# Chunk order and product scheme of the Fox layer's input projection: v chunks first, all q chunks through the seven-product path

A Trainium2 kernel in raw Bass, reviewed for correctness before it was run.

## The reference

~~~python
import math
import jax, jax.numpy as jnp
from jax import lax
import numpy as np
D_MODEL = 1024
BATCH = 1
SEQ = 512
DEPTH = 2
HEAD_DIM = 64
N_TOK_HEADS = 12
TOK_W = N_TOK_HEADS * HEAD_DIM
N_MEM_HEADS = 4
MEM_W = N_MEM_HEADS * HEAD_DIM
MIX_W = TOK_W + MEM_W
N_MEM = 256
Q_BLOCK = 128
DECAY_LORA = 64
AAA_LORA = 64
GATE_LORA = 128
RWKV_SHIFT_W = 3 * TOK_W + DECAY_LORA + AAA_LORA + GATE_LORA
RWKV_IN_W = RWKV_SHIFT_W + MEM_W
FOX_IN_W = 4 * TOK_W + N_TOK_HEADS + MEM_W
N_EXPERTS = 64
TOP_K = 6
D_EXPERT = 256
D_SHARED = 256
ROUTED_SCALE = 2.5
EXPERT_BLOCK = 128
N_FOX_LAYERS = (DEPTH + 1) // 2
N_RWKV_LAYERS = DEPTH // 2
DEEPNORM_ALPHA = (2 * DEPTH) ** 0.25
DEEPNORM_BETA = (8 * DEPTH) ** -0.25
LN_EPS = 1e-5
GN_EPS = 64e-5
kernel_name = 'hybrid_fox_rwkv7_memxattn_moe_deepnorm'
def layer_norm(x, g, b):
    xf = x.astype(jnp.float32)
    mu = jnp.mean(xf, axis=-1, keepdims=True)
    var = jnp.mean(jnp.square(xf - mu), axis=-1, keepdims=True)
    return ((xf - mu) * lax.rsqrt(var + LN_EPS) * g + b).astype(x.dtype)
def token_shift(h):
    return jnp.pad(h[:, :-1], ((0, 0), (1, 0), (0, 0)))
def split_heads(t, n_heads):
    return t.reshape(t.shape[0], t.shape[1], n_heads, HEAD_DIM)
def memory_cross_attention(q_mem, k_mem, v_mem):
    B_, S_, _ = q_mem.shape
    q = split_heads(q_mem, N_MEM_HEADS)
    s = jnp.einsum('bshd,bmhd->bhsm', q, k_mem).astype(jnp.float32) * (HEAD_DIM ** -0.5)
    p = jax.nn.softmax(s, axis=-1).astype(v_mem.dtype)
    return jnp.einsum('bhsm,bmhd->bshd', p, v_mem).reshape(B_, S_, MEM_W)
def forgetting_attention(q, k, v, c):
    cT = jnp.swapaxes(c, 1, 2)
    scale = HEAD_DIM ** -0.5
    n_blocks = q.shape[1] // Q_BLOCK
    outs = []
    for blk in range(n_blocks):
        q0 = blk * Q_BLOCK
        q1 = q0 + Q_BLOCK
        s = jnp.einsum('bqhd,bkhd->bhqk', q[:, q0:q1], k[:, :q1]).astype(jnp.float32) * scale
        s = s + cT[:, :, q0:q1, None] - cT[:, :, None, :q1]
        causal = jnp.arange(q1)[None, :] <= jnp.arange(q0, q1)[:, None]
        s = jnp.where(causal, s, -jnp.inf)
        p = jax.nn.softmax(s, axis=-1).astype(v.dtype)
        outs.append(jnp.einsum('bhqk,bkhd->bqhd', p, v[:, :q1]))
    return jnp.concatenate(outs, axis=1)
def fox_mix(x, w_in, b_f):
    h = x @ w_in
    q, k, v, og, fl, q_mem = jnp.split(
        h, [TOK_W, 2 * TOK_W, 3 * TOK_W, 4 * TOK_W, 4 * TOK_W + N_TOK_HEADS], axis=-1)
    log_f = jax.nn.log_sigmoid((fl + b_f).astype(jnp.float32))
    c = jnp.cumsum(log_f, axis=1)
    o = forgetting_attention(split_heads(q, N_TOK_HEADS), split_heads(k, N_TOK_HEADS),
                             split_heads(v, N_TOK_HEADS), c)
    tok = o.reshape(x.shape[0], x.shape[1], TOK_W) * jax.nn.sigmoid(og)
    return tok.astype(x.dtype), q_mem
def wkv7_scan(r, w, k, v, a, b):
    B_, S_, H_, N_ = r.shape
    def step(state, inp):
        r_t, w_t, k_t, v_t, a_t, b_t = inp
        sa = jnp.einsum('bhij,bhj->bhi', state, a_t)
        state = (state * w_t[:, :, None, :] + sa[..., None] * b_t[:, :, None, :]
                 + v_t[..., None] * k_t[:, :, None, :])
        return state, jnp.einsum('bhij,bhj->bhi', state, r_t)
    xs = tuple(jnp.moveaxis(t, 1, 0) for t in (r, w, k, v, a, b))
    state0 = jnp.zeros((B_, H_, N_, N_), jnp.float32)
    _, y = lax.scan(step, state0, xs)
    return jnp.moveaxis(y, 0, 1)
def rwkv7_mix(x, w_in, mu, w0, w2, a0, a2, g2, k_k, k_a, r_k, lnx_g, lnx_b):
    B_, S_, _ = x.shape
    h = x @ w_in
    hs = h[..., :RWKV_SHIFT_W].astype(jnp.float32)
    hs = hs + mu * (token_shift(hs) - hs)
    r, k, v, wd, ad, gd = jnp.split(
        hs, [TOK_W, 2 * TOK_W, 3 * TOK_W, 3 * TOK_W + DECAY_LORA, 3 * TOK_W + DECAY_LORA + AAA_LORA], axis=-1)
    q_mem = h[..., RWKV_SHIFT_W:]
    w = -jax.nn.softplus(-(w0 + jnp.tanh(wd) @ w2)) - 0.5
    decay = jnp.exp(-jnp.exp(w))
    a = jax.nn.sigmoid(a0 + ad @ a2)
    g = jax.nn.sigmoid(gd) @ g2
    kk = split_heads(k * k_k, N_TOK_HEADS)
    kk = kk / jnp.maximum(jnp.sqrt(jnp.sum(kk * kk, axis=-1, keepdims=True)), 1e-12)
    k = k * (1.0 + (a - 1.0) * k_a)
    rh = split_heads(r, N_TOK_HEADS)
    kh = split_heads(k, N_TOK_HEADS)
    vh = split_heads(v, N_TOK_HEADS)
    ah = split_heads(a, N_TOK_HEADS)
    y = wkv7_scan(rh, split_heads(decay, N_TOK_HEADS), kh, vh, -kk, kk * ah)
    m = jnp.mean(y, axis=-1, keepdims=True)
    var = jnp.mean(jnp.square(y - m), axis=-1, keepdims=True)
    y = ((y - m) * lax.rsqrt(var + GN_EPS)).reshape(B_, S_, TOK_W) * lnx_g + lnx_b
    y = split_heads(y, N_TOK_HEADS) + jnp.sum(rh * kh * r_k, axis=-1, keepdims=True) * vh
    tok = y.reshape(B_, S_, TOK_W) * g
    return tok.astype(x.dtype), q_mem
def moe_ffn(x2, w_router, router_bias, w_gate, w_up, w_down, w_sh_gate, w_sh_up, w_sh_down):
    T = x2.shape[0]
    TK = T * TOP_K
    scores = jax.nn.sigmoid((x2 @ w_router).astype(jnp.float32))
    _, idx = lax.top_k(scores + router_bias.astype(jnp.float32), TOP_K)
    gate = jnp.take_along_axis(scores, idx, axis=1)
    gate = gate / jnp.sum(gate, axis=-1, keepdims=True) * ROUTED_SCALE
    e = idx.reshape(-1)
    tok = jnp.arange(TK, dtype=jnp.int32) // TOP_K
    gflat = gate.reshape(-1)
    counts = jnp.bincount(e, length=N_EXPERTS)
    padded = (counts + EXPERT_BLOCK - 1) // EXPERT_BLOCK * EXPERT_BLOCK
    ends = jnp.cumsum(padded)
    starts = ends - padded
    order = jnp.argsort(e)
    e_sorted = e[order]
    rank = jnp.arange(TK, dtype=jnp.int32) - (jnp.cumsum(counts) - counts)[e_sorted]
    dest = starts[e_sorted] + rank
    n_slots = TK + N_EXPERTS * EXPERT_BLOCK
    n_blocks = n_slots // EXPERT_BLOCK
    slot_tok = jnp.full((n_slots,), T, jnp.int32).at[dest].set(tok[order])
    slot_gate = jnp.zeros((n_slots,), jnp.float32).at[dest].set(gflat[order])
    block_exp = jnp.minimum(
        jnp.searchsorted(ends, jnp.arange(n_blocks, dtype=ends.dtype) * EXPERT_BLOCK, side='right'),
        N_EXPERTS - 1)
    x_pad = jnp.concatenate([x2, jnp.zeros((1, x2.shape[1]), x2.dtype)], axis=0)
    def body(acc, blk):
        tok_b, gate_b, eb = blk
        xb = x_pad[tok_b]
        hb = jax.nn.silu(xb @ w_gate[eb]) * (xb @ w_up[eb])
        yb = hb @ w_down[eb]
        return acc.at[tok_b].add((yb * gate_b[:, None]).astype(acc.dtype)), None
    acc, _ = lax.scan(body, jnp.zeros((T + 1, x2.shape[1]), x2.dtype),
                      (slot_tok.reshape(n_blocks, EXPERT_BLOCK),
                       slot_gate.reshape(n_blocks, EXPERT_BLOCK), block_exp))
    shared = (jax.nn.silu(x2 @ w_sh_gate) * (x2 @ w_sh_up)) @ w_sh_down
    return acc[:T] + shared
def setup_inputs(seed: int = 0) -> dict:
    key = jax.random.key(seed)
    ks = jax.random.split(key, 32)
    n = lambda k, shape: jax.random.normal(k, shape, jnp.float32)
    D = D_MODEL
    NF, NR = N_FOX_LAYERS, N_RWKV_LAYERS
    return {
        'x': n(ks[0], (BATCH, SEQ, D)),
        'mem': n(ks[1], (BATCH, N_MEM, D)),
        'mem_ln_g': 1.0 + 0.02 * n(ks[2], (D,)),
        'mem_ln_b': 0.02 * n(ks[3], (D,)),
        'w_mem_kv': n(ks[4], (D, 2 * MEM_W)) * D ** -0.5,
        'fox_w_in': n(ks[5], (NF, D, FOX_IN_W)) * D ** -0.5,
        'fox_b_f': 2.0 + 0.5 * n(ks[6], (NF, N_TOK_HEADS)),
        'rwkv_w_in': n(ks[7], (NR, D, RWKV_IN_W)) * D ** -0.5,
        'rwkv_mu': jax.random.uniform(ks[8], (NR, RWKV_SHIFT_W), jnp.float32),
        'rwkv_w0': -2.0 + 1.5 * n(ks[9], (NR, TOK_W)),
        'rwkv_w2': n(ks[10], (NR, DECAY_LORA, TOK_W)) * 0.5 * DECAY_LORA ** -0.5,
        'rwkv_a0': 0.5 * n(ks[11], (NR, TOK_W)),
        'rwkv_a2': n(ks[12], (NR, AAA_LORA, TOK_W)) * 0.5 * AAA_LORA ** -0.5,
        'rwkv_g2': n(ks[13], (NR, GATE_LORA, TOK_W)) * GATE_LORA ** -0.5,
        'rwkv_k_k': 1.0 + 0.1 * n(ks[14], (NR, TOK_W)),
        'rwkv_k_a': 1.0 + 0.1 * n(ks[15], (NR, TOK_W)),
        'rwkv_r_k': 0.1 * n(ks[16], (NR, N_TOK_HEADS, HEAD_DIM)),
        'rwkv_lnx_g': 1.0 + 0.02 * n(ks[17], (NR, TOK_W)),
        'rwkv_lnx_b': 0.02 * n(ks[18], (NR, TOK_W)),
        'w_out': n(ks[19], (DEPTH, MIX_W, D)) * MIX_W ** -0.5 * DEEPNORM_BETA,
        'ln1_g': 1.0 + 0.02 * n(ks[20], (DEPTH, D)),
        'ln1_b': 0.02 * n(ks[21], (DEPTH, D)),
        'w_router': n(ks[22], (DEPTH, D, N_EXPERTS)) * D ** -0.5,
        'router_bias': 0.01 * n(ks[23], (DEPTH, N_EXPERTS)),
        'w_exp_gate': n(ks[24], (DEPTH, N_EXPERTS, D, D_EXPERT)) * D ** -0.5,
        'w_exp_up': n(ks[25], (DEPTH, N_EXPERTS, D, D_EXPERT)) * D ** -0.5,
        'w_exp_down': n(ks[26], (DEPTH, N_EXPERTS, D_EXPERT, D)) * D_EXPERT ** -0.5 * DEEPNORM_BETA,
        'w_sh_gate': n(ks[27], (DEPTH, D, D_SHARED)) * D ** -0.5,
        'w_sh_up': n(ks[28], (DEPTH, D, D_SHARED)) * D ** -0.5,
        'w_sh_down': n(ks[29], (DEPTH, D_SHARED, D)) * D_SHARED ** -0.5 * DEEPNORM_BETA,
        'ln2_g': 1.0 + 0.02 * n(ks[30], (DEPTH, D)),
        'ln2_b': 0.02 * n(ks[31], (DEPTH, D)),
    }
def reference(x, mem, mem_ln_g, mem_ln_b, w_mem_kv, fox_w_in, fox_b_f, rwkv_w_in, rwkv_mu,
              rwkv_w0, rwkv_w2, rwkv_a0, rwkv_a2, rwkv_g2, rwkv_k_k, rwkv_k_a, rwkv_r_k,
              rwkv_lnx_g, rwkv_lnx_b, w_out, ln1_g, ln1_b, w_router, router_bias,
              w_exp_gate, w_exp_up, w_exp_down, w_sh_gate, w_sh_up, w_sh_down, ln2_g, ln2_b):
    B_, S_, D = x.shape
    kv = layer_norm(mem, mem_ln_g, mem_ln_b) @ w_mem_kv
    k_mem = split_heads(kv[..., :MEM_W], N_MEM_HEADS)
    v_mem = split_heads(kv[..., MEM_W:], N_MEM_HEADS)
    for i in range(DEPTH):
        j = i // 2
        if i % 2 == 0:
            tok, q_mem = fox_mix(x, fox_w_in[j], fox_b_f[j])
        else:
            tok, q_mem = rwkv7_mix(x, rwkv_w_in[j], rwkv_mu[j], rwkv_w0[j], rwkv_w2[j], rwkv_a0[j],
                                   rwkv_a2[j], rwkv_g2[j], rwkv_k_k[j], rwkv_k_a[j], rwkv_r_k[j],
                                   rwkv_lnx_g[j], rwkv_lnx_b[j])
        mem_out = memory_cross_attention(q_mem, k_mem, v_mem)
        mixed = jnp.concatenate([tok, mem_out.astype(tok.dtype)], axis=-1) @ w_out[i]
        x = layer_norm(DEEPNORM_ALPHA * x + mixed, ln1_g[i], ln1_b[i])
        ffn = moe_ffn(x.reshape(B_ * S_, D), w_router[i], router_bias[i], w_exp_gate[i], w_exp_up[i],
                      w_exp_down[i], w_sh_gate[i], w_sh_up[i], w_sh_down[i]).reshape(B_, S_, D)
        x = layer_norm(DEEPNORM_ALPHA * x + ffn, ln2_g[i], ln2_b[i])
    return x
_drawn_inputs = setup_inputs
def setup_inputs(seed=0):
    import zlib
    import numpy as np
    out = dict(_drawn_inputs(seed))
    spreads = {}
    factors = {'mem_ln_g': 5.24,
     'rwkv_w2': 3.202,
     'rwkv_k_k': 2.849,
     'rwkv_lnx_g': 4.712,
     'rwkv_lnx_b': 4.843}
    for name, (base, spread) in spreads.items():
        noise = np.random.default_rng([zlib.crc32(name.encode()), seed]).standard_normal(out[name].shape)
        drawn = base * np.exp(spread * noise) if base else spread * noise
        out[name] = __import__('jax').numpy.asarray(drawn.astype(out[name].dtype))
    for name, factor in factors.items():
        out[name] = (out[name] * factor).astype(out[name].dtype)
    return out
~~~

## The kernel before

This version passed the check below.

Parts that the change does not touch are left out, as marked.

~~~python
from contextlib import ExitStack
import numpy as np
import concourse.bass as bass
from concourse import mybir
F32, BF16, F16, I32, U32 = mybir.dt.float32, mybir.dt.bfloat16, mybir.dt.float16, mybir.dt.int32, mybir.dt.uint32
ALU, ACT, AX = mybir.AluOpType, mybir.ActivationFunctionType, mybir.AxisListType
P = 128
D = 1024
T = 512
NT = T // P
KD = D // P
DEPTH = 2
HD = 64
NH = 12
NMH = 4
TOKW = NH * HD
MEMW = NMH * HD
NMEM = 256
E = 64
TOPK = 6
FE = 256
SLOTS = 64
PAIRS = E // 2
LEVELS = T // SLOTS
EXTRA = LEVELS - 1
RUN = 8
MAX_PASSES = PAIRS + T * TOPK // SLOTS
NOBODY = 4096
PASS_STEPS = 2
WSLOTS = 3
PAD_PAIR = PAIRS // 2
BY_VECTOR = 2
BY_TENSOR = TOPK - BY_VECTOR
FIXED = 4
ROUNDS = 5
HALF = (PAIRS - 2) // ROUNDS // 2
ROUTED_SCALE = 2.5
ALPHA = (2 * DEPTH) ** 0.25
LN_EPS = 1e-5
BW = 32
BLOCKS = P // BW
GN_EPS = 64e-5
HALF_K = KD // 2
HALF_T = T // 2
# ... lines 45 to 56 left out
class Phase(ExitStack):
# ... lines 58 to 60 left out
    def sem(self, name):
        self.sems.append(self.nc.alloc_semaphore(name=name))
# ... lines 63 to 71 left out
def constants(K, scope):
    nc = K.nc
    def sb(name, shape, dt=F32):
        return scope.enter_context(nc.sbuf_tensor(name, shape, dt))
# ... lines 76 to 108 left out
    K.constants_made = scope.enter_context(nc.semaphore("constants_made"))
# ... lines 110 to 175 left out
class FirstPass:
    def __init__(self, K, L, scope):
        def sb(name, shape, dt):
            return scope.enter_context(K.nc.sbuf_tensor(f"first_{name}{L}", shape, dt, side="right"))
        def sem(name):
            return scope.enter_context(K.nc.semaphore(f"first_{name}{L}"))
# ... lines 182 to 188 left out
    def one_hot(self, dve):
        K = self.K
# ... lines 191 to 209 left out
    def gather(self, pool, L):
        K = self.K
# ... lines 212 to 218 left out
class SharedExpert:
    def __init__(self, K, L):
        self.room, self.gate_room = ExitStack(), ExitStack()
        scope = self.room
        self.hidden = scope.enter_context(K.nc.sbuf_tensor(f"sh_h{L}", [P, 2, T], F32, side="right"))
        self.src = K.in_["w_sh_down"][L].rearrange("(j p) d -> p j d", p=P)
        self.first = FirstPass(K, L, self.room)
        self.gate = self.gate_room.enter_context(K.nc.sbuf_tensor(f"w_shg{L}", [P, KD * FE], F32, side="right"))
        self.gate_src = K.in_["w_sh_gate"][L].rearrange("(p k) f -> p (k f)", k=KD)
        self.bias = self.gate_room.enter_context(K.nc.sbuf_tensor(f"router_bias{L}", [P, 1, E], F32, side="right"))
        self.bias_src = K.in_["router_bias"][L:L + 1, :].broadcast_to([P, E])
        self.bias_loaded = scope.enter_context(K.nc.semaphore(f"router_bias{L}_loaded"))
        self.loaded = scope.enter_context(K.nc.semaphore(f"w_shd{L}_loaded"))
        self.gate_loaded = scope.enter_context(K.nc.semaphore(f"w_shg{L}_loaded"))
# ... lines 233 to 238 left out
def routed_experts_tables(K, L, shared):
    nc, X, XT, ident = K.nc, K.X, K.XT, K.ident
    B = K.banks
    with Phase(nc) as scope:
        def sb(name, shape, dt=F32):
            return scope.enter_context(nc.sbuf_tensor(f"{name}{L}", shape, dt))
# ... lines 245 to 284 left out
        with nc.Block() as block:
# ... lines 286 to 346 left out
            def _(act):
                act.activation(negexp[:], B[2][:, 0:NT * E].rearrange("p (t e) -> p t e", t=NT), ACT.Exp, scale=-1.0).then_inc(negexp_done, 1)
                for j in range(2):
                    act.wait_ge(sh_gu, j + 1)
# ... lines 351 to 447 left out
def expert_loop(K, L, shared, out=None, next_weights=None):
    nc, B, ident = K.nc, K.banks, K.ident
    with Phase(nc) as scope:
        def sb(name, shape, dt=F32):
            return scope.enter_context(nc.sbuf_tensor(f"{name}{L}", shape, dt))
# ... lines 453 to 537 left out
        def keep_xt(eng, s, n, half):
            eng.wait_ge(x_turned, 2 * n + 1 + half)
            dst = xt_room[:, (2 + s) * D + half * 512:(2 + s) * D + half * 512 + 512]
            if half == 0:
                eng.activation(dst, B[0][:], ACT.Copy).then_inc(xt_a, 1)
            else:
                eng.tensor_copy(dst, B[1][:]).then_inc(xt_d, 1)
# ... lines 545 to 585 left out
        def keep_y(eng, s, n, half):
# ... lines 587 to 589 left out
            if half == 0:
                eng.activation(dst, B[5][:], ACT.Copy).then_inc(y_a, 1)
            else:
                eng.tensor_copy(dst, B[6][:]).then_inc(y_d, 1)
# ... lines 594 to 728 left out
class Combination:
# ... lines 730 to 786 left out
    def sums(self, dve):
        K, X, B = self.K, self.K.X, self.K.banks
# ... lines 789 to 805 left out
    def scale(self, act):
        K = self.K
        for t in range(NT):
            for j in range(BY_TENSOR):
                act.activation(self.diagonal[:, t, j, :], K.ident[:], ACT.Copy,
                               scale=K.gates[:, t, BY_VECTOR + j:BY_VECTOR + j + 1]).then_inc(self.diagonals, 1)
        for t in range(NT):
            self.ln.root(act, t)
# ... lines 814 to 817 left out
class LayerNorm:
    def __init__(self, K, scope, name, g, b, room=None):
# ... lines 820 to 823 left out
        else:
            self.g = scope.enter_context(nc.sbuf_tensor(f"{name}_g", [P, D], F32))
            self.b = scope.enter_context(nc.sbuf_tensor(f"{name}_b", [P, D], F32))
        self.stats = scope.enter_context(nc.sbuf_tensor(f"{name}_stats", [P, 2, 6], F32))
        four = scope.enter_context(nc.sbuf_tensor(f"{name}_mv", [P, 4], F32))
# ... lines 829 to 855 left out
class TileTurner:
# ... lines 857 to 870 left out
    def parts(self, t, half):
        dst = self.K.XT[:, 4 * half:4 * half + 4, t * P:(t + 1) * P]
        return dst, self.banks[2 * t + half][:].rearrange("p (q t) -> p q t", q=4)
    def copy(self, act, t):
        for half in range(2 if t < NT - 1 else 1):
            act.wait_ge(self.turned, 2 * t + half + 1)
            act.activation(*self.parts(t, half), ACT.Copy).then_inc(self.by_act, 1)
    def await_tile(self, eng, t):
        eng.wait_ge(self.by_act, min(2 * t + 2, 2 * NT - 1))
# ... lines 880 to 884 left out
class Turner:
# ... lines 886 to 905 left out
    def copy_even(self, act):
        for k in range(0, self.n_blocks, 2):
            act.wait_ge(self.turned, k + 1)
            act.activation(self.dst[:, k, :], self.K.banks[k % self.n_banks][:, 0:self.n_tiles * P], ACT.Copy).then_inc(self.by_act, 1)
    def copy_odd(self, dve):
        for k in range(1, self.n_blocks, 2):
# ... lines 912 to 918 left out
WC = 256
def fox_layer(K, L, j, make_constants):
    nc, B, arena = K.nc, K.banks, K.arena
    at = [0]
    def carve(parts, shape):
# ... lines 924 to 926 left out
        return view.rearrange("p (a b) -> p a b", a=shape[0])
    qT = carve(P, (NH // 2, T))
    kT = carve(P, (NH // 2, T))
    v = carve(P, (NT, TOKW))
    sgT = carve(P, (TOKW // P, T))
    qmT = carve(P, (NMH // 2, T))
    probT = carve(P, (2 * NT, T)).rearrange("p (e b) t -> p e b t", e=2)
    w_mem = carve(P, (KD, 2 * MEMW))
    prob = [w_mem.rearrange("p k n -> p (k n)")[:, s * T:(s + 1) * T] for s in range(4)]
    x_sums = carve(P, (3 * HALF_K, HALF_T))
    at[0] -= 3 * HALF_K * HALF_T + KD * 2 * MEMW
    room = arena[:, at[0] - NT * D:at[0]]
    NM = NMEM // P
    M = room[:, 0:NM * D].rearrange("p (t d) -> p t d", t=NM)
    MT = room[:, NM * D:NM * D + KD * NMEM].rearrange("p (k t) -> p k t", k=KD)
    w_in = K.in_["fox_w_in"][j].rearrange("(p k) n -> p k n", k=KD)
    mem_room = ExitStack()
    K.k_memT = mem_room.enter_context(nc.sbuf_tensor("k_memT", [P, NMH // 2, NMEM], F32, side="right"))
    c_parts = mem_room.enter_context(nc.sbuf_tensor("c_parts", [P, NH // 2, T], BF16, side="right"))
    K.v_mem = mem_room.enter_context(nc.sbuf_tensor("v_mem", [P, NMEM // P, MEMW], F32, side="right"))
    with Phase(nc) as scope:
        def sb(name, shape, dt=F32):
            return scope.enter_context(nc.sbuf_tensor(name, shape, dt))
        def sem(name):
            return scope.sem(f"foxin_{name}")
        NB = 3
        wc = [K.room[:, s, :].rearrange("p (k n) -> p k n", k=KD) if s < 2 else sb(f"foxw{s}", [P, KD, WC])[:] for s in range(NB)]
        wf = sb("foxwf", [P, KD, NH])
        bf = sb("foxbf", [NH, 1])
        fl = room[0:NH, NM * D:NM * D + T]
        cT = sb("foxcT", [NH, T])
        chunks = [("q", c) for c in range(3)] + [("k", c) for c in range(3)] + [("v", c) for c in range(3)] \
            + [("g", c) for c in range(3)] + [("m", 0)]
        first_col = {"q": 0, "k": TOKW, "v": 2 * TOKW, "g": 3 * TOKW, "m": 4 * TOKW + NH}
        turner = Turner(K, scope, "fox_turn", K.X[:].rearrange("p t (q k) -> p t k q", k=KD), K.XT, NT, n_banks=KD)
        x_loaded = [sem(f"x_loaded{t}") for t in range(NT)]
        loaded = [sem(f"loaded{s}") for s in range(NB)]
        loaded_f, made, kept_a, kept_d = sem("loaded_f"), sem("made"), sem("kept_a"), sem("kept_d")
        f_made, f_steps, f_act, c_kept, c_moved = (sem(n) for n in ("f_made", "f_steps", "f_act", "c_kept", "c_moved"))
        ones_row = sem("ones_row")
        part = [sb(f"fox_part{i}", [NH, T], BF16) for i in range(3)]
        ln = LayerNorm(K, scope, "mem_ln", K.in_["mem_ln_g"].rearrange("(a d) -> a d", a=1),
                       K.in_["mem_ln_b"].rearrange("(a d) -> a d", a=1))
        mem_turner = Turner(K, scope, "mem_turn", M.rearrange("p t (q k) -> p t k q", k=KD), MT, NM)
        loaded_mem, loaded_kv = sem("loaded_mem"), sem("loaded_kv")
        chunks += [("K", 0), ("V", 0)]
        MEM_AT = 8
        more_x = sb("fox_more_x", [P, 2 * HALF_K, HALF_T])
        sum_x = [x_sums[:, HALF_K * i:HALF_K * (i + 1), :] for i in range(3)] + [more_x[:, HALF_K * i:HALF_K * (i + 1), :] for i in range(2)]
        sum_w = sb("fox_sum_w", [P, 5, HALF_K, P])
        x_summed, w_summed, joins, seeded = sem("x_summed"), sem("w_summed"), sem("joins"), sem("seeded")
        seven = [n for n, (kind, c) in enumerate(chunks) if kind in "qkgm" and n >= 2]
        def made_by(n):
            return sum(7 if i in seven else 2 for i in range(n))
        def kept_by_act(n):
            return sum(i not in seven for i in range(n))
        def bank_of(n, o):
            return B[4 * (1 - n % 2) + 2 + o]
        def product_of(n, m):
            return B[4 * (1 - n % 2) + m // 2][:, HALF_T * (m % 2):HALF_T * (m % 2 + 1)]
        def x_part(k, t):
            return K.XT[:, HALF_K * k:HALF_K * (k + 1), HALF_T * t:HALF_T * (t + 1)]
        def w_part(n, o, k):
            return wc[n % NB][:, HALF_K * k:HALF_K * (k + 1), o * P:(o + 1) * P]
        with nc.Block() as block:
            @block.sync
            def _(sp):
                for t in range(NT):
                    sp.dma_start(K.X[:, t, :], K.in_["x"][0, t * P:(t + 1) * P, :]).then_inc(x_loaded[t], 16)
                sp.dma_start(wf[:], w_in[:, :, 4 * TOKW:4 * TOKW + NH]).then_inc(loaded_f, 16)
                sp.dma_start(bf[:], K.in_["fox_b_f"][j].rearrange("(h a) -> h a", a=1)).then_inc(loaded_f, 16)
                for n, (kind, c) in enumerate(chunks):
                    if n == 1:
                        sp.dma_start(M, K.in_["mem"][0].rearrange("(t p) d -> p t d", p=P)).then_inc(loaded_mem, 16)
                        ln.load(sp)
                    if n == NB:
                        sp.dma_start(w_mem, K.in_["w_mem_kv"].rearrange("(p k) n -> p k n", k=KD)).then_inc(loaded_kv, 16)
                    if kind in "KV":
                        continue
                    if n >= NB:
                        sp.wait_ge(made, made_by(n - NB + 1))
                    c0 = first_col[kind] + c * WC
                    sp.dma_start(wc[n % NB], w_in[:, :, c0:c0 + WC]).then_inc(loaded[n % NB], 16)
                sp.wait_ge(c_kept, 1)
                sp.wait_ge(ones_row, 1)
                for i in range(3):
                    for e in range(2):
                        sp.dma_start(c_parts[HD * e + i:HD * e + i + 1].rearrange("p h t -> p (h t)"), part[i][e:NH:2, :]).then_inc(c_moved, 16)
                sp.wait_ge(c_moved, 16 * 6)
            @block.gpsimd
            def _(pool):
                make_constants(pool)
                pool.memset(c_parts[:], 0.0).then_inc(ones_row, 1)
                pool.wait_ge(ones_row, 1)
                for i, n in enumerate(seven):
                    pool.wait_ge(loaded[n % NB], 16 * (n // NB + 1))
                    for q, (one, two, op) in enumerate((((1, 0), (1, 1), ALU.add), ((0, 0), (0, 1), ALU.add), ((0, 0), (1, 1), ALU.add),
                                                        ((1, 0), (0, 0), ALU.subtract), ((0, 1), (1, 1), ALU.subtract))):
                        if i:
                            pool.wait_ge(made, made_by(seven[i - 1]) + q + 3)
                        pool.tensor_tensor(sum_w[:, q], w_part(n, *one), w_part(n, *two), op).then_inc(w_summed, 1)
            @block.tensor
            def _(pe):
                def seven_products(n):
                    i = seven.index(n)
                    pe.wait_ge(x_summed, 5)
                    pe.wait_ge(f_steps, 1)
                    pairs = ((w_part(n, 0, 0), sum_x[0]), (w_part(n, 1, 1), sum_x[1]), (sum_w[:, 0], x_part(0, 0)), (sum_w[:, 1], x_part(1, 1)),
                             (sum_w[:, 2], sum_x[2]), (sum_w[:, 3], sum_x[3]), (sum_w[:, 4], sum_x[4]))
                    for m, (w, x) in enumerate(pairs):
                        if m >= 2:
                            pe.wait_ge(w_summed, 5 * i + m - 1)
# ... lines 1039 to 1044 left out
                for k in range(KD):
                    turner.await_block(pe, k)
                    last = pe.matmul(B[0][0:NH, :], wf[:, k, :], K.XT[:, k, :], start=(k == 0), stop=(k == KD - 1))
                last.then_inc(f_made, 1)
                for n, (kind, c) in enumerate(chunks):
                    if kind in "KV":
                        pe.wait_ge(loaded_kv, 16)
                        mem_turner.await_all(pe)
                    else:
                        pe.wait_ge(loaded[n % NB], 16 * (n // NB + 1))
                    if n >= 2:
                        pe.wait_ge(kept_a, kept_by_act(n - 1))
                        pe.wait_ge(kept_d, n - 1)
                    if n == MEM_AT + 1:
                        mem_turner.await_all(pe)
                    if n in seven:
                        seven_products(n)
                        continue
                    for o in range(2):
                        bank = bank_of(n, o)
                        if kind == "K":
                            for k in range(KD):
                                last = pe.matmul(bank[:, 0:NMEM], w_mem[:, k, o * P:(o + 1) * P], MT[:, k, :],
                                                 start=(k == 0), stop=(k == KD - 1))
                        elif kind == "V":
                            for k in range(KD):
                                last = pe.matmul(bank[:, 0:MEMW], MT[:, k, o * P:(o + 1) * P], w_mem[:, k, MEMW:2 * MEMW],
                                                 start=(k == 0), stop=(k == KD - 1))
                        elif kind == "q":
                            for k in range(KD):
                                last = pe.matmul(bank[:], wc[n % NB][:, k, o * P:(o + 1) * P], K.XT[:, k, :],
                                                 start=(k == 0), stop=(k == KD - 1))
                        else:
                            for t in range(2):
                                for k in range(KD):
                                    tt = 2 * o + t
                                    last = pe.matmul(bank[:, t * WC:(t + 1) * WC], K.XT[:, k, tt * P:(tt + 1) * P], wc[n % NB][:, k, :],
                                                     start=(k == 0), stop=(k == KD - 1))
                        last.then_inc(made, 1)
                    if n == MEM_AT:
                        pe.wait_ge(kept_a, kept_by_act(n))
                        pe.wait_ge(kept_d, n)
                        pe.wait_ge(ln.done, 2 * NM)
                        pe.wait_ge(c_kept, 1)
                        mem_turner.turn(pe)
            def keep(eng, n, o, is_act, kept):
                kind, c = chunks[n]
                eng.wait_ge(made, made_by(n) + 1 + o)
                bank = bank_of(n, o)
                if kind == "q":
                    out, src, scale = qT[:, 2 * c + o, :], bank[:], HD ** -0.5
                elif kind == "K":
                    out, src, scale = K.k_memT[:, o, :], bank[:, 0:NMEM], 1.0
                elif kind == "V":
                    out, src, scale = K.v_mem[:, o, :], bank[:, 0:MEMW], 1.0
                else:
                    out, src, scale = v[:, 2 * o:2 * o + 2, c * WC:(c + 1) * WC], bank[:].rearrange("p (t c) -> p t c", t=2), 1.0
                last = eng.activation(out, src, ACT.Copy, scale=scale) if is_act else eng.tensor_scalar_mul(out, src, scale)
                last.then_inc(kept, 1)
            def joined(n):
                kind, c = chunks[n]
                return {"q": qT, "k": kT, "m": qmT, "g": sgT}[kind][:, 2 * c:2 * c + 2, :]
            def quarters(n):
                return [[joined(n)[:, o, HALF_T * t:HALF_T * (t + 1)] for t in range(2)] for o in range(2)]
            def join(dve, step, n):
                m3, m4, m2, m5, m1, m6, m7 = (product_of(n, m) for m in range(7))
                (c11, c12), (c21, c22) = quarters(n)
                dve.wait_ge(made, made_by(n) + 4)
                seeds = 4 * seven.index(n)
                dve.wait_ge(seeded, seeds + 2)
                step.inc(dve.tensor_tensor(c12, c12, m5, ALU.add))
                step.inc(dve.tensor_tensor(c21, c21, m4, ALU.add))
                dve.wait_ge(seeded, seeds + 4)
                step.inc(dve.tensor_tensor(c11, c11, m4, ALU.add))
                step(dve.tensor_tensor(c22, c22, m1, ALU.add))
                step.inc(dve.tensor_tensor(c11, c11, m5, ALU.subtract))
                step(dve.tensor_tensor(c22, c22, m2, ALU.subtract))
                dve.wait_ge(made, made_by(n + 1))
                dve.tensor_tensor(c11, c11, m7, ALU.add)
                dve.tensor_tensor(c22, c22, m3, ALU.add).then_inc(kept_d, 1)
            def seed(act, n):
                (c11, c12), (c21, c22) = quarters(n)
                for out, m in ((c12, 0), (c21, 2), (c11, 4), (c22, 5)):
                    act.wait_ge(made, made_by(n) + m - m % 2 + 2)
                    act.activation(out, product_of(n, m), ACT.Copy).then_inc(seeded, 1)
            @block.scalar
            def _(act):
                turner.copy_even(act)
                for t in range(NM):
                    ln.root(act, t)
                for n, (kind, c) in enumerate(chunks):
                    if n not in seven:
                        keep(act, n, 0, True, kept_a)
                    else:
                        seed(act, n)
                    if n in seven and kind != "k":
                        act.wait_ge(kept_d, n + 1)
                        act.activation(joined(n), joined(n), ACT.Sigmoid if kind == "g" else ACT.Copy, scale=1.0 if kind == "g" else HD ** -0.5)
                    if n == MEM_AT:
                        mem_turner.copy_even(act)
                    if n == 0:
                        act.wait_ge(f_steps, 2)
                        act.activation(cT[:], cT[:], ACT.Exp, scale=-1.0).then_inc(f_act, 1)
                    if n == 1:
                        act.wait_ge(f_steps, 3)
                        act.activation(cT[:], cT[:], ACT.Ln).then_inc(f_act, 1)
            @block.vector
            def _(dve):
                step = Chain(dve, f_steps)
                turner.copy_odd(dve)
                turner.await_all(dve)
                for i, (one, two, op) in enumerate((((0, 1), (1, 1), ALU.subtract), ((1, 0), (0, 0), ALU.subtract), ((0, 0), (1, 1), ALU.add),
                                                    ((0, 0), (0, 1), ALU.add), ((1, 0), (1, 1), ALU.add))):
                    dve.tensor_tensor(sum_x[i], x_part(*one), x_part(*two), op).then_inc(x_summed, 1)
# ... lines 1159 to 1161 left out
                join_step = Chain(dve, joins)
                for n, (kind, c) in enumerate(chunks):
                    if n in seven:
                        join(dve, join_step, n)
                    else:
# ... lines 1167 to 1210 left out
class BlockSolver:
# ... lines 1212 to 1216 left out
    def take_room(self, scope, n_room=None):
        def sb(n, size):
            return scope.enter_context(self.K.nc.sbuf_tensor(f"solver_{n}{self.name}", [P, size], F32, side="right"))
# ... lines 1220 to 1273 left out
def attention(K, L, scope, pairs, d, w_out, solvers=None, bases=None, first_chunk=None):
    nc, B = K.nc, K.banks
    def sb(nm, shape, dt=F32):
        return scope.enter_context(nc.sbuf_tensor(f"att{L}_{nm}", shape, dt))
# ... lines 1278 to 1280 left out
    N, NP, PER = len(units), len(pairs), 2 * NT
    BUFS, AHEAD = 4, 3
# ... lines 1283 to 1298 left out
    def sync(sp):
# ... lines 1300 to 1305 left out
        else:
            w_out.load(sp)
            sp.dma_start(K.k_kept, K.k_memT[:]).then_inc(K.mem_stored, 16)
            sp.dma_start(K.v_kept, K.v_mem[:]).then_inc(K.mem_stored, 16)
            sp.wait_ge(K.mem_stored, 32)
    def gpsimd(pool):
# ... lines 1312 to 1318 left out
    def tensor(pe):
        def scores(n):
# ... lines 1321 to 1326 left out
            if kind == "tok":
# ... lines 1328 to 1332 left out
                for rows, bank in halves:
                    pe.matmul(bank[:, t * P:(t + 1) * P], K.ident16[:], K.causal[:], start=False, stop=True, skip_group_check=True).then_inc(scored, 1)
            else:
                for rows, bank in halves:
                    pe.matmul(bank[:, 0:w], d["qmT"][rows, i, t * P:(t + 1) * P], K.k_memT[rows, i, :], start=True, stop=True).then_inc(scored, 1)
        def turn(n):
            pe.wait_ge(normed, n + 1)
# ... lines 1340 to 1374 left out
    def scalar(act):
        for n in range(N + AHEAD):
# ... lines 1377 to 1383 left out
            if solvers is not None and 1 <= n <= N:
                m = n - 1
                act.wait_ge(inverted, m + 1)
                pr = prob[m % BUFS][:, 0:P * n_blocks(m)]
                act.activation(pr, pr, ACT.Copy, scale=inv[:, m % BUFS:m % BUFS + 1]).then_inc(normed, 1)
            if n >= AHEAD:
                m = n - AHEAD
# ... lines 1391 to 1395 left out
                act.activation(probT[j % 2][:, e, 0:nb, t * P:(t + 1) * P],
                               B[4 + m % 2][:, 0:nb * P].rearrange("p (b q) -> p b q", b=nb), ACT.Copy).then_inc(kept, 1)
        if first_chunk is not None:
            first_chunk.keep(act)
    def vector(dve):
        step = Chain(dve, steps)
        def leave(j):
# ... lines 1403 to 1405 left out
            if kind == "tok":
                dve.tensor_tensor(K.XT[:, i, :], o, d["sgT"][:, i, :], ALU.mult).then_inc(out, 1)
            else:
                dve.tensor_copy(K.XT[:, TOKW // P + i, :], o).then_inc(out, 1)
        pieces = solvers[1].solve(dve) if solvers is not None else iter(())
        for n in range(N + 1):
# ... lines 1412 to 1444 left out
LAST_PLACES = ((1, 1, 1), (1, 1, 2))
class OutWeights:
    places = ()
    def __init__(self, K, scope, L):
        self.src = K.in_["w_out"][L].rearrange("(k p) n -> p k n", p=P)
        self.tile = scope.enter_context(K.nc.sbuf_tensor(f"w_out{L}", [P, KD, D], F32))
        self.loaded = scope.enter_context(K.nc.semaphore(f"w_out{L}_loaded"))
# ... lines 1452 to 1455 left out
class LateOutWeights:
    ORDER = (6, 7, 0, 1, 2, 3, 4, 5)
    BANKS = (0, 1, 2, 7, 5, 6, 3, 4)
    places = ((0, 1, 0), (0, 1, 1), (0, 1, 2), (1, 0, 1), (1, 0, 2))
    def __init__(self, K, scope, L, first_six, last_two):
# ... lines 1461 to 1463 left out
        self.loaded = {k: scope.enter_context(K.nc.semaphore(f"w_out{L}_rows{k}_loaded")) for k in (6, 0, 2, 4)}
# ... lines 1465 to 1475 left out
def output_projection(K, L, w_out, shared, tiles_ready=0):
    nc, B, X = K.nc, K.banks, K.X
    with Phase(nc) as scope:
# ... lines 1479 to 1486 left out
        with nc.Block() as block:
# ... lines 1488 to 1545 left out
            def _(dve):
                for t in range(NT):
                    for n in range(2):
# ... lines 1549 to 1552 left out
                        bank = B[w_out.BANKS[i] if tiles_ready else 4 + i % 4]
                        dve.scalar_tensor_tensor(xs, xs, ALPHA, bank[:], ALU.mult, ALU.add).then_inc(added, 1)
                    dve.wait_ge(added, 2 * t + 2)
                    ln.normalize(dve, X[:, t, :], t)
                tiles.copy_last(dve)
C0 = float(np.exp(-0.5))
TILES = TOKW // P
N_VEC = 20 + 5 * TILES
WBUFS = 2
IN_ORDER = (9, 0, 3, 6, 1, 4, 7, 2, 5, 8, 10)
MU, W0, A0, KK, KA, RK = 0, 20, 26, 32, 38, 44
GROUPS, GH = 3, 4
def rwkv_layer(K, L, j, finish_last):
# ... lines 1566 to 1573 left out
    R = Names()
# ... lines 1575 to 1591 left out
    with ExitStack() as outer:
        def sbo(name, shape, dt=F32):
            return outer.enter_context(nc.sbuf_tensor(f"rwkv_{name}", shape, dt))
# ... lines 1595 to 1599 left out
        with Phase(nc) as scope:
            def sb(name, shape, dt=F32):
                return scope.enter_context(nc.sbuf_tensor(f"rwkv_{name}", shape, dt))
            weights = RwkvWeights(K, scope, R, j)
            finish_last(weights)
            R.QT5 = outer.enter_context(nc.sbuf_tensor("rwkv_QT5", [P, NH, P], F32, side="right"))
            K.k_memT = outer.enter_context(nc.sbuf_tensor("k_memT_back", [P, NMH // 2, NMEM], F32, side="right"))
            K.v_mem = outer.enter_context(nc.sbuf_tensor("v_mem_back", [P, NMEM // P, MEMW], F32, side="right"))
# ... lines 1608 to 1649 left out
def rwkv_inputs(K, R, j, weights, qmT, solvers, sems):
    nc, B = K.nc, K.banks
    with ExitStack() as scope:
        def sb(name, shape, dt=F32):
            return scope.enter_context(nc.sbuf_tensor(f"rin_{name}", shape, dt))
# ... lines 1655 to 1677 left out
        AR = R.AR.rearrange("p (i c) (x t) -> p i c x t", i=TILES, x=2)
# ... lines 1679 to 1692 left out
        with nc.Block() as block:
            @block.sync
            def _(sp):
                for n in range(WBUFS, n_tiles):
                    sp.wait_ge(made, n - WBUFS + 1)
                    weights.load(sp, n)
                    if n == WBUFS:
                        sp.dma_start(K.k_memT[:], K.k_kept).then_inc(K.mem_back, 16)
                        sp.dma_start(K.v_mem[:], K.v_kept).then_inc(K.mem_back, 16)
                    if n == base(1) + 12:
                        sp.wait_ge(diag_kept, solvers[0].heads.stop)
# ... lines 1704 to 1799 left out
            def _(act):
# ... lines 1801 to 1822 left out
                def exponents(i):
# ... lines 1824 to 1828 left out
                    for c in range(NT):
                        act.activation(ep[s][:, c, :], Sx[s][:, c, :], ACT.Exp, bias=mid[s][:, 0, c:c + 1], scale=-C0)
                        act.activation(en[s][:, c, :], Sx[s][:, c, 1:P + 1], ACT.Exp, bias=mid[s][:, 1, c:c + 1], scale=C0)
                    act.activation(R.f[:, i, 0:NT - 1], fa[s][:], ACT.Exp, scale=-C0).then_inc(decayed, 1)
                def root(i):
                    act.wait_ge(ssd, i + 1)
                    wait_from(act, norm, i)
                    act.activation(nrm[:], side(i)[:], ACT.Sqrt).then_inc(rooted, 1)
                def keep_v(i):
                    act.wait_ge(v_t, i + 1)
                    act.activation(R.V[:, :, i * P:(i + 1) * P], side(i)[:].rearrange("p (t d) -> p t d", t=NT), ACT.Copy).then_inc(v_k, 1)
                extras = {1: [(bend, 0)], 2: [(gate, 0)]}
                for i in range(TILES):
# ... lines 1842 to 1845 left out
                for i in range(n_tiles):
                    act.wait_ge(made, i + 1)
                    if i < n_mixed:
                        if i >= 2:
                            act.wait_ge(mixed, i - 1)
                        act.activation(h[i % 2][:, 1:T + 1], main(i)[:], ACT.Copy).then_inc(copied, 1)
                    else:
                        act.activation(qmT[:, i - n_mixed, :], main(i)[:], ACT.Copy, scale=HD ** -0.5).then_inc(copied, 1)
                    for what, m in extras.get(i, ()):
                        what(m)
# ... lines 1856 to 1922 left out
def rwkv_chunks(K, R, j, bases, solvers, attend, w_out):
    nc, B = K.nc, K.banks
    with Phase(nc) as scope:
        def sb(name, shape, dt=F32):
            return scope.enter_context(nc.sbuf_tensor(f"rck_{name}", shape, dt))
        def sem(name):
            return scope.sem(f"rck_{name}")
        W = [R.W[:, s * NH:(s + 1) * NH, :] for s in range(2)]
        Tm, Xm, QT5, QT6 = R.Tm, R.Xm, R.QT5, R.QT6
        A = sb("A", [P, NH, 3 * P])
# ... lines 1933 to 1946 left out
        BR, KA_, KR = slice(0, P), slice(P, 2 * P), slice(2 * P, 3 * P)
        EVEN, ODD, STATE = 5, 6, 7
        OUT = (3, 4)
# ... lines 1950 to 2014 left out
        def keep_tokens(act, n):
            u = 0
            for dst in (R.bT, R.kT):
                for i0, ni in ((0, 4), (4, 2)):
                    act.wait_ge(tok_t, 4 * n + u + 1)
                    act.activation(dst[:, i0:i0 + ni, tokens(n)], B[3 + u % 2][:, 0:ni * P].rearrange("p (i t) -> p i t", i=ni),
                                   ACT.Copy).then_inc(tok_k, 1)
                    u += 1
        def keep_l(dve, n):
# ... lines 2024 to 2060 left out
        S = [solvers[s].w_room[:, TILES * P:TILES * (P + HD)].rearrange("p (i d) -> p i d", i=TILES) for s in range(2)]
# ... lines 2062 to 2068 left out
        with nc.Block() as block:
# ... lines 2070 to 2081 left out
            def _(pool):
# ... lines 2083 to 2104 left out
                pool.affine_select(out=own, in_=own, compare_op=ALU.is_ge, fill=0.0, base=0,
                                   pattern=[[-2, TILES], [-1, 2], [0, HD]], channel_multiplier=1).then_inc(scale_steps, 1)
                pool.wait_ge(scale_steps, 2)
                pool.affine_select(out=own, in_=own, compare_op=ALU.is_ge, fill=0.0, base=0,
                                   pattern=[[2, TILES], [1, 2], [0, HD]], channel_multiplier=-1).then_inc(scale_steps, 1)
                att.gpsimd(pool)
                for c in range(NT):
# ... lines 2112 to 2298 left out
            def _(act):
                def keep_x5(n):
                    for g in range(GROUPS):
                        act.wait_ge(x5_made, GROUPS * n + g + 1)
                        act.activation(Xm[:, group(g), :], bank4(g), ACT.Copy).then_inc(x5_kept, 1)
                def keep_x6(n):
                    for g in range(GROUPS):
                        act.wait_ge(x6_made, GROUPS * n + g + 1)
                        act.activation(Xm[:, group(g), :], bank4(g), ACT.Copy).then_inc(x6_kept, 1)
                def keep_y(c):
                    for o, _ in parts:
                        act.wait_ge(y_made, 2 * c + o + 1)
                        act.activation(yT[:, columns(o)], part_of((EVEN, ODD), o), ACT.Copy).then_inc(y_kept, 1)
                def keep_deviations(c):
                    wait_from(act, scaled, 2 * c)
                    for o, _ in parts:
                        act.wait_ge(dev_made, 2 * c + o + 1)
                        act.activation(dev[:, columns(o)], part_of(OUT, o), ACT.Copy).then_inc(dev_kept, 1)
                        act.activation(sq[:, columns(o)], part_of(OUT, o), ACT.Square).then_inc(sq_kept, 1)
                def root(c):
# ... lines 2319 to 2324 left out
                for c in range(NT):
                    n = c + 1
                    act.wait_ge(z_made, n)
                    act.activation(by_parity(Z, 0), state_bank(0), ACT.Copy).then_inc(z_even, 1)
                    if c:
                        keep_deviations(c - 1)
                    act.wait_ge(u_made, n)
                    act.activation(by_parity(U, 0), state_bank(0), ACT.Copy).then_inc(u_even, 1)
                    if c:
                        root(c - 1)
# ... lines 2335 to 2344 left out
            def _(dve):
# ... lines 2346 to 2376 left out
                def update_state(c):
# ... lines 2378 to 2385 left out
                    else:
                        dve.tensor_tensor(new[:], stp, decay, ALU.mult).then_inc(s_done, 1)
                dve.scalar_tensor_tensor(center[:], K.heads[:], -1.0 / HD, K.ident[:], ALU.mult, ALU.add).then_inc(center_made, 1)
                att.vector(dve)
                for q in range(2 * GROUPS):
# ... lines 2391 to 2425 left out
def shared_state(nc, scope, ins):
    def sb(name, shape, dt=F32):
        return scope.enter_context(nc.sbuf_tensor(name, shape, dt))
    def sem(name):
        return scope.enter_context(nc.semaphore(name))
    K = Names()
    K.nc, K.in_ = nc, ins
    K.banks = [scope.enter_context(nc.psum_tensor(f"bank{i}", [P, 512], F32)) for i in range(8)]
# ... lines 2434 to 2440 left out
    K.k_kept = nc.dram_tensor("k_kept", [P, NMH // 2, NMEM], F32).ap()
    K.v_kept = nc.dram_tensor("v_kept", [P, NMEM // P, MEMW], F32).ap()
    K.mem_stored, K.mem_back = sem("mem_stored"), sem("mem_back")
    K.x_rows = nc.dram_tensor("x_rows", [T, D], F32).ap()
    K.y_rows = nc.dram_tensor("y_rows", [TOPK * T, D], F32).ap()
    K.blocks_in = nc.dram_tensor("blocks_in", [NH, NT, BLOCKS, BW, BW], F32).ap()
    K.blocks_out = nc.dram_tensor("blocks_out", [NT, BLOCKS, BW, NH, BW], F32).ap()
# ... lines 2448 to 2453 left out
def decoder_trunk(nc, ins, out):
    with ExitStack() as scope:
        K = shared_state(nc, scope, ins)
# ... lines 2457 to 2466 left out
_INS = ["x", "mem", "mem_ln_g", "mem_ln_b", "w_mem_kv", "fox_w_in", "fox_b_f", "rwkv_w_in", "rwkv_mu", "rwkv_w0",
# ... lines 2468 to 2470 left out
def kernel(**inputs):
# ... lines 2472 to 2477 left out
    for name in _INS:
        a = _np.ascontiguousarray(inputs[name])
        arrays[f"in_{name}_dram"] = a
        aps[name] = nc.dram_tensor(f"in_{name}_dram", a.shape, _mybir.dt.from_np(a.dtype), kind="ExternalInput").ap()
    out = nc.dram_tensor("out_dram", (1, T, D), F32, kind="ExternalOutput").ap()
# ... lines 2483 to 2486 left out
~~~

## The change

The Fox input projection computes 256-column chunks, most of them as 2x2 block products with seven multiplications instead of eight. Two q chunks still ran as plain matmuls because they came first, before the block sums were ready. The change puts the three v chunks first, since they use the plain path anyway and cover the time in which the sums are made, so every q, k, g and m chunk can take the seven-product path. The plain q branch in the tensor program and the scale in `keep` are then unnecessary and are removed.

~~~diff
--- before.py
+++ after.py
@@ -954,9 +954,9 @@
         wf = sb("foxwf", [P, KD, NH])
         bf = sb("foxbf", [NH, 1])
         fl = room[0:NH, NM * D:NM * D + T]
         cT = sb("foxcT", [NH, T])
-        chunks = [("q", c) for c in range(3)] + [("k", c) for c in range(3)] + [("v", c) for c in range(3)] \
+        chunks = [("v", c) for c in range(3)] + [("q", c) for c in range(3)] + [("k", c) for c in range(3)] \
             + [("g", c) for c in range(3)] + [("m", 0)]
         first_col = {"q": 0, "k": TOKW, "v": 2 * TOKW, "g": 3 * TOKW, "m": 4 * TOKW + NH}
         turner = Turner(K, scope, "fox_turn", K.X[:].rearrange("p t (q k) -> p t k q", k=KD), K.XT, NT, n_banks=KD)
         x_loaded = [sem(f"x_loaded{t}") for t in range(NT)]
@@ -974,9 +974,9 @@
         more_x = sb("fox_more_x", [P, 2 * HALF_K, HALF_T])
         sum_x = [x_sums[:, HALF_K * i:HALF_K * (i + 1), :] for i in range(3)] + [more_x[:, HALF_K * i:HALF_K * (i + 1), :] for i in range(2)]
         sum_w = sb("fox_sum_w", [P, 5, HALF_K, P])
         x_summed, w_summed, joins, seeded = sem("x_summed"), sem("w_summed"), sem("joins"), sem("seeded")
-        seven = [n for n, (kind, c) in enumerate(chunks) if kind in "qkgm" and n >= 2]
+        seven = [n for n, (kind, c) in enumerate(chunks) if kind in "qkgm"]
         def made_by(n):
             return sum(7 if i in seven else 2 for i in range(n))
         def kept_by_act(n):
             return sum(i not in seven for i in range(n))
@@ -1069,12 +1069,8 @@
                         elif kind == "V":
                             for k in range(KD):
                                 last = pe.matmul(bank[:, 0:MEMW], MT[:, k, o * P:(o + 1) * P], w_mem[:, k, MEMW:2 * MEMW],
                                                  start=(k == 0), stop=(k == KD - 1))
-                        elif kind == "q":
-                            for k in range(KD):
-                                last = pe.matmul(bank[:], wc[n % NB][:, k, o * P:(o + 1) * P], K.XT[:, k, :],
-                                                 start=(k == 0), stop=(k == KD - 1))
                         else:
                             for t in range(2):
                                 for k in range(KD):
                                     tt = 2 * o + t
@@ -1090,17 +1086,15 @@
             def keep(eng, n, o, is_act, kept):
                 kind, c = chunks[n]
                 eng.wait_ge(made, made_by(n) + 1 + o)
                 bank = bank_of(n, o)
-                if kind == "q":
-                    out, src, scale = qT[:, 2 * c + o, :], bank[:], HD ** -0.5
-                elif kind == "K":
-                    out, src, scale = K.k_memT[:, o, :], bank[:, 0:NMEM], 1.0
+                if kind == "K":
+                    out, src = K.k_memT[:, o, :], bank[:, 0:NMEM]
                 elif kind == "V":
-                    out, src, scale = K.v_mem[:, o, :], bank[:, 0:MEMW], 1.0
+                    out, src = K.v_mem[:, o, :], bank[:, 0:MEMW]
                 else:
-                    out, src, scale = v[:, 2 * o:2 * o + 2, c * WC:(c + 1) * WC], bank[:].rearrange("p (t c) -> p t c", t=2), 1.0
-                last = eng.activation(out, src, ACT.Copy, scale=scale) if is_act else eng.tensor_scalar_mul(out, src, scale)
+                    out, src = v[:, 2 * o:2 * o + 2, c * WC:(c + 1) * WC], bank[:].rearrange("p (t c) -> p t c", t=2)
+                last = eng.activation(out, src, ACT.Copy) if is_act else eng.tensor_copy(out, src)
                 last.then_inc(kept, 1)
             def joined(n):
                 kind, c = chunks[n]
                 return {"q": qT, "k": kT, "m": qmT, "g": sgT}[kind][:, 2 * c:2 * c + 2, :]
~~~

## The check

The check is the build for the chip, then a run in the instruction-level simulator with its race detector on. The run must end, and the outputs must be finite and agree with the reference within bounds. The ways it can end:

A. it passes
B. a data race: two accesses to the same memory (SBUF, PSUM or DRAM) that nothing orders, a PSUM bank conflict among them
C. a semaphore race: a wait that different increments can meet, or an increment or clear that is not ordered with a wait and can change what the wait sees
D. deadlock or hang: instructions wait on each other for ever, whether the build finds the cycle, the simulator stops, or the run times out
E. NaN or inf turns up in an output or on the way
F. wrong values: finite, but they differ from the reference by more than the check allows
G. a read of memory that was never written or still holds another tile's data, or an access out of bounds
H. the build refuses the kernel: no space, an operand or instruction that the hardware rules do not allow, or a check of the builder such as low-precision accumulation
I. the chip stops the program with an error

## The review, before the run

New chunk order by index: v 0–2, q 3–5, k 6–8, g 9–11, m 12, K 13, V 14. `seven` is now [3..12]. It was [2, 3, 4, 5, 9, 10, 11, 12], with v at 6–8.

**Least trusted place: steps keyed to a chunk number.** `MEM_AT = 8` is not in the diff. Chunk 8 used to be `("v", 2)`, a plain chunk. It is now `("k", 2)`, which is in `seven`.

In the tensor program the loop body reads `if n in seven: seven_products(n); continue`. The only visible `mem_turner.turn(pe)` stands after that, at the end of the body, under `if n == MEM_AT:`. For n = 8 the `continue` is now taken, so the turn is never emitted. The six omitted lines before the f matmuls cannot hold a substitute. Chunk 8 was not a seven chunk before, and a second turn there would have doubled the old one.

The consumers are still emitted:
- ScalarE has no `continue`. At n = 8 it runs `seed(act, 8)` and then `mem_turner.copy_even(act)`, whose first wait is `turned >= 1`. Nothing increments `turned`.
- TensorE at n = 9 passes `kept_a >= kept_by_act(8)` = 3 and `kept_d >= 8`. It then meets `if n == MEM_AT + 1: mem_turner.await_all(pe)`, which needs the copies that ScalarE and VectorE never make.

`made` stops at `made_by(9)` = 3·2 + 6·7 = 48. Sync needs `made_by(10)` = 55 before loading chunk 12, and GpSimd cannot finish its sums for chunk 10. No engine can release another.

**Is anything wrong earlier?**
- Banks: chunk 0 writes B[6], B[7]; chunk 1 writes B[2], B[3]; chunk 2 writes B[6], B[7] after `kept_a >= 1` and `kept_d >= 1`. Chunk 3 writes B[0..3] after both counts reach 2. The f result in B[0] is protected by `pe.wait_ge(f_steps, 1)`. Chunk 4 takes B[4..7] after counts of 3. Safe.
- Turner banks: the f matmuls call `turner.await_block` for every block before chunk 0 starts, so XT is complete and the banks are free.
- Weight slots: chunk n ≥ 3 loads after `made_by(n - 2)`, when the last reader of that slot has finished. GpSimd's sums of that slot are done by then, because the products wait on `w_summed`. Safe.
- `sum_w` reuse: GpSimd waits for `made_by(seven[i-1]) + q + 3`, which means product q + 2, the reader of sum q, is done. This holds for consecutive seven chunks.
- `seeded` and `w_summed` counts use `seven.index(n)`, so they follow the new list. `kept_d` still rises once per chunk.
- q scale: each q chunk in `seven` gets `HD ** -0.5` in the final Copy after `kept_d >= n + 1`. Dropping the scale from `keep` loses nothing.
- `keep` for v: output and source are both [P, 2, 256], fp32 from PSUM. `tensor_copy` in place of a multiplication by 1.0 is fine.
- Forget-gate steps on ScalarE at n = 0 and n = 1 sit on plain chunks before and after the change.
- `w_mem`, `x_sums`, M and MT keep their places. `fl` shares MT's space, but MT is never written now.

Numerically, two more q chunks use the seven-product scheme, which the other chunks already passed with. No new shape or operand form should trouble the build.

The visible orderings up to chunk 8 are closed, so the missing transposes should be the first failure.

A 2%, B 1%, C 1%, D 93%, E 0.5%, F 1%, G 0.5%, H 0.5%, I 0.5%.

Forecast: D

## The result

The version deadlocked.

~~~text
DeadlockException: Deadlock detected!
simulate(): machine quiescent with 26 timeline(s) still parked — deadlock:
  core 0 I-1048: parked on SemWait { wait: SyncWait { sync_type: semaphore, id: 140, ant_name: Some("mem_turn_turned"), wait_mode: sem_ge_imm, wait_value: Some(1), wait_reg: None }, receive_overhead_ns: 8 }
  core 0 I-1050: parked on DeviceAcquire { device: Engine { engine: Activation, component: WAIT_STAGE }, role: OTHER, parts: DeviceParts { mask: 65535, mode: 0 } }
  core 0 I-1052: parked on DeviceAcquire { device: Engine { engine: Activation, component: WAIT_STAGE }, role: OTHER, parts: DeviceParts { mask: 65535, mode: 0 } }
  core 0 I-1054: parked on DeviceAcquire { device: Engine { engine: Activation, component: WAIT_STAGE }, role: OTHER, parts: DeviceParts { mask: 65535, mode: 0 } }
  core 0 I-1056: parked on DeviceAcquire { device: Engine { engine: Activation, component: WAIT_STAGE }, role: OTHER, parts: DeviceParts { mask: 65535, mode: 0 } }
  core 0 I-1058: parked on DeviceAcquire { device: Engine { engine: Activation, component: WAIT_STAGE }, role: OTHER, parts: DeviceParts { mask: 65535, mode: 0 } }
  core 0 I-1060: parked on DeviceAcquire { device: Engine { engine: Activation, component: WAIT_STAGE }, role: OTHER, parts: DeviceParts { mask: 65535, mode: 0 } }
  core 0 I-1062: parked on DeviceAcquire { device: Engine { engine: Activation, component: WAIT_STAGE }, role: OTHER, parts: DeviceParts { mask: 65535, mode: 0 } }
  core 0 I-1064: parked on DeviceAcquire { device: Engine { engine: Activation, component: WAIT_STAGE }, role: OTHER, parts: DeviceParts { mask: 65535, mode: 0 } }
  core 0 I-1070: parked on DeviceAcquire { device: Engine { engine: Activation, component: ISSUE_QUEUE }, role: OTHER, parts: DeviceParts { mask: 65535, mode: 0 } }
  core 0 I-1256: parked on SemWait { wait: SyncWait { sync_type: semaphore, id: 140, ant_name: Some("mem_turn_turned"), wait_mode: sem_ge_imm, wait_value: Some(2), wait_reg: None }, receive_overhead_ns: 7 }
  core 0 I-1258: parked on DeviceAcquire { device: Engine { engine: DVE, component: WAIT_STAGE }, role: OTHER, parts: DeviceParts { mask: 65535, mode: 0 } }
  core 0 I-1260: parked on DeviceAcquire { device: Engine { engine: DVE, component: WAIT_STAGE }, role: OTHER, parts: DeviceParts { mask: 65535, mode: 0 } }
  core 0 I-1262: parked on DeviceAcquire { device: Engine { engine: DVE, component: WAIT_STAGE }, role: OTHER, parts: DeviceParts { mask: 65535, mode: 0 } }
[cut]
~~~

## The repair

A later version passed the same check. Against the failing version:

~~~diff
--- before.py
+++ after.py
@@ -1050,18 +1050,23 @@
                     if kind in "KV":
                         pe.wait_ge(loaded_kv, 16)
                         mem_turner.await_all(pe)
                     else:
                         pe.wait_ge(loaded[n % NB], 16 * (n // NB + 1))
                     if n >= 2:
                         pe.wait_ge(kept_a, kept_by_act(n - 1))
                         pe.wait_ge(kept_d, n - 1)
                     if n == MEM_AT + 1:
+                        pe.wait_ge(kept_a, kept_by_act(MEM_AT))
+                        pe.wait_ge(kept_d, MEM_AT)
+                        pe.wait_ge(ln.done, 2 * NM)
+                        pe.wait_ge(c_kept, 1)
+                        mem_turner.turn(pe)
                         mem_turner.await_all(pe)
                     if n in seven:
                         seven_products(n)
                         continue
                     for o in range(2):
                         bank = bank_of(n, o)
                         if kind == "K":
                             for k in range(KD):
                                 last = pe.matmul(bank[:, 0:NMEM], w_mem[:, k, o * P:(o + 1) * P], MT[:, k, :],
@@ -1071,24 +1076,18 @@
                                 last = pe.matmul(bank[:, 0:MEMW], MT[:, k, o * P:(o + 1) * P], w_mem[:, k, MEMW:2 * MEMW],
                                                  start=(k == 0), stop=(k == KD - 1))
                         else:
                             for t in range(2):
                                 for k in range(KD):
                                     tt = 2 * o + t
                                     last = pe.matmul(bank[:, t * WC:(t + 1) * WC], K.XT[:, k, tt * P:(tt + 1) * P], wc[n % NB][:, k, :],
                                                      start=(k == 0), stop=(k == KD - 1))
                         last.then_inc(made, 1)
-                    if n == MEM_AT:
-                        pe.wait_ge(kept_a, kept_by_act(n))
-                        pe.wait_ge(kept_d, n)
-                        pe.wait_ge(ln.done, 2 * NM)
-                        pe.wait_ge(c_kept, 1)
-                        mem_turner.turn(pe)
             def keep(eng, n, o, is_act, kept):
                 kind, c = chunks[n]
                 eng.wait_ge(made, made_by(n) + 1 + o)
                 bank = bank_of(n, o)
                 if kind == "K":
                     out, src = K.k_memT[:, o, :], bank[:, 0:NMEM]
                 elif kind == "V":
                     out, src = K.v_mem[:, o, :], bank[:, 0:MEMW]
                 else:
~~~

## Which parts matter

Each of these was run through the same check:

- only the part of the repair at lines 1059 to 1059 (from `mem_turner.await_all(pe)`) of the failing version: passed the check
- only the part of the repair at lines 1080 to 1085 (from `if n == MEM_AT:`) of the failing version: deadlocked, as before

## Why

**The fault.** The tensor program issues the transposes of the memory rows at the bottom of the body of its chunk loop, under `if n == MEM_AT:` with `MEM_AT = 8`. Higher in the same body stands:

```
if n in seven:
    seven_products(n)
    continue
```

Before the change, chunk 8 was `("v", 2)`. It was not in `seven`, so control reached the bottom and `mem_turner.turn(pe)` was emitted.

The change puts v at 0–2, q at 3–5 and k at 6–8, and `seven` becomes [3..12]. Chunk 8 is now `("k", 2)`, so the `continue` is taken while the program is being written. The four waits and the turn below it go into no instruction stream. `MEM_AT` itself did not change; what chunk 8 is did.

**How the message comes about.** This is a missing producer rather than two operations in the wrong order.

- ScalarE has no `continue`. At n = 8 it runs `seed(act, 8)` and then `mem_turner.copy_even(act)`. The first wait there, at k = 0, is for `turned >= 1`. That is I-1048, parked on `mem_turn_turned` with value 1. The Activation entries behind it are held in its wait stage and issue queue.
- I-1256 waits for the same semaphore at value 2, and the DVE entries follow it. Value 2 fits the odd copies, whose loop starts at k = 1. Their wait line is not printed.
- TensorE finishes chunk 8 and comes to n = 9. It passes `kept_a >= 3` and `kept_d >= 8`, then reaches `mem_turner.await_all(pe)`. The copies it waits for stand behind the parked waits, and those waits need a turn that TensorE's program does not contain.
- `made` stays at `made_by(9)` = 3·2 + 6·7 = 48. GpSimd needs 51 before its first sum for chunk 10, and sync needs 55 before it loads chunk 12.

The list is cut, so the TensorE, GpSimd and sync entries are worked out from the code.

**The repair.** The insertion before line 1059 emits the turn under `if n == MEM_AT + 1:`, above the `continue`, just before the wait for its result. Run alone, it passed. It is a cure: the transposes exist again, and the outputs agreed with the reference.

The place in the tensor program is nearly the intended one, after chunk 8's products and before chunk 9's. It now also follows the wait for chunk 9's weights. Their load needs only `made_by(7)` = 34, so that wait can be met.

Deleting lines 1080–1085 has nothing to do with the fault. Alone it deadlocked as before, and the insertion passed with those lines still there, since nothing is emitted from them.

Of the five inserted lines, the waits on `kept_a` and `kept_d` repeat the waits already made at n = 9: `kept_by_act(n - 1)` and `n - 1` are the same values there. The wait on `c_kept` has a likely purpose, though the uses of `fl` are not printed: `fl` occupies part of the room of `MT`, which the turn's copies overwrite. The wait on `ln.done` stands for M being normalised. Inserting the turn without any of these waits was not run, nor was moving `MEM_AT` to a plain chunk, so the runs do not show which of the waits are needed.

## On a chip

Yes, the kernel would hang on a chip: no emitted instruction raises `mem_turn_turned`, and ScalarE, VectorE and TensorE all depend on it. This rests on the code and on the Trainium skill's page on debugging hangs, which lists an unsatisfiable set of semaphore waits as a cause of kernel hangs; it was not run on a chip.

## The review in hindsight

The review was right in letter and cause. The deciding step was to look for "steps keyed to a chunk number" that the diff does not touch, and to work out what chunk 8 had become under the new order. It then compared engines: TensorE skips the rest of the body by `continue`, while ScalarE emits its copies for the same n.

It also addressed the gap left by the omitted lines, arguing that a second turn there "would have doubled the old one" in the passing version. The run confirms the predicted first wait, `turned >= 1`, exactly.

One phrase is loose. "GpSimd cannot finish its sums for chunk 10" understates it: with `made` at 48 and the first wait at 51, GpSimd cannot start them.

## What to carry to other kernels

When a list that drives a loop is reordered or an index set such as `seven` is widened, look up every fixed index into it (`MEM_AT`, `n == 0`, `n == NB`) and check what kind of element now stands there. In a loop that emits instructions, a `continue` silently drops everything below it in the loop body for that trip. Trace the trip on each engine, and confirm that every wait still has an emitted instruction that increments its semaphore.
